# A change to a kernel

A Trainium2 kernel in Tile for eight cores. Each change is traced through the code before it is run; then its result is given, and at the end why.

## The inputs

From the reference program:

~~~python
D_MODEL = 1024
BATCH = 1
SEQ = 2048
DEPTH = 1
CHUNK = 64
N_HEADS_TOTAL = 16
HEAD_DIM = D_MODEL // N_HEADS_TOTAL
N_HEADS_A = 4
LEFT_CHUNKS = 8
BAND = (LEFT_CHUNKS + 1) * CHUNK
MAX_REL = 128
N_HEADS_B = 4
Q_BLOCK = 128
N_HEADS_C = 8
DECAY_LORA = D_MODEL // 16
AAA_LORA = D_MODEL // 16
GATE_LORA = D_MODEL // 8
WIDTH_A = N_HEADS_A * HEAD_DIM
WIDTH_B = N_HEADS_B * HEAD_DIM
WIDTH_C = N_HEADS_C * HEAD_DIM
MIX_WIDTH = WIDTH_A + WIDTH_B + WIDTH_C
COLS_A = 3 * WIDTH_A
COLS_B = 3 * WIDTH_B + N_HEADS_B
COLS_C = 3 * WIDTH_C + DECAY_LORA + AAA_LORA + GATE_LORA
IN_COLS = COLS_A + COLS_B + COLS_C
C_SPLITS = [int(s) for s in np.cumsum([WIDTH_C, WIDTH_C, WIDTH_C, DECAY_LORA, AAA_LORA])]
D_FF = ((8 * D_MODEL // 3 + 127) // 128) * 128
CONV_W = 3
RMS_EPS = 1e-6
LNX_EPS = 64e-5
NEG_INF = -1e30
kernel_name = "hybrid_chunked_fox_rwkv7_convglu"
_drawn_inputs = setup_float32
def setup_float32(seed: int = 0) -> dict:
    key = jax.random.key(0)
    ks = iter(jax.random.split(key, 32))
    nrm = lambda shape, s: jax.random.normal(next(ks), shape, jnp.float32) * s
    L = DEPTH
    return {
        "x": jax.random.normal(next(ks), (BATCH, SEQ, D_MODEL), jnp.float32),
        "mix_norm_g": 1.0 + nrm((L, D_MODEL), 0.02),
        "w_in": nrm((L, D_MODEL, IN_COLS), D_MODEL ** -0.5),
        "q_norm_a": 1.0 + nrm((L, HEAD_DIM), 0.02),
        "k_norm_a": 1.0 + nrm((L, HEAD_DIM), 0.02),
        "rel_bias": nrm((L, N_HEADS_A, 2 * MAX_REL + 1), 0.5),
        "q_norm_b": 1.0 + nrm((L, HEAD_DIM), 0.02),
        "k_norm_b": 1.0 + nrm((L, HEAD_DIM), 0.02),
        "forget_bias": 3.0 + nrm((L, N_HEADS_B), 0.5),
        "shift_mu": jax.random.uniform(next(ks), (L, COLS_C), jnp.float32),
        "w0": -2.0 + nrm((L, WIDTH_C), 0.5),
        "w2": nrm((L, DECAY_LORA, WIDTH_C), 0.5 * DECAY_LORA ** -0.5),
        "a0": nrm((L, WIDTH_C), 0.1),
        "a2": nrm((L, AAA_LORA, WIDTH_C), AAA_LORA ** -0.5),
        "g2": nrm((L, GATE_LORA, WIDTH_C), GATE_LORA ** -0.5),
        "k_k": 0.85 + nrm((L, N_HEADS_C, HEAD_DIM), 0.05),
        "k_a": 1.0 + nrm((L, N_HEADS_C, HEAD_DIM), 0.05),
        "r_k": nrm((L, N_HEADS_C, HEAD_DIM), 0.1),
        "lnx_g": 1.0 + nrm((L, WIDTH_C), 0.02),
        "lnx_b": nrm((L, WIDTH_C), 0.02),
        "w_out": nrm((L, MIX_WIDTH, D_MODEL), MIX_WIDTH ** -0.5),
        "ffn_norm_g": 1.0 + nrm((L, D_MODEL), 0.02),
        "w_up": nrm((L, D_MODEL, 2 * D_FF), D_MODEL ** -0.5),
        "conv_w": nrm((L, CONV_W, D_FF), CONV_W ** -0.5),
        "conv_b": nrm((L, D_FF), 0.02),
        "w_down": nrm((L, D_FF, D_MODEL), D_FF ** -0.5),
    }
def setup_float32(seed=0):
    import zlib
    import numpy as np
    out = dict(_drawn_inputs(seed))
    spreads = {}
    factors = {'mix_norm_g': 3.333,
     'q_norm_a': 8.0,
     'k_norm_a': 8.0,
     'rel_bias': 3.243,
     'q_norm_b': 8.0,
     'k_norm_b': 8.0,
     'w2': 2.832,
     'a0': 3.545,
     'k_k': 7.831,
     'lnx_g': 8.0,
     'lnx_b': 7.6,
     'ffn_norm_g': 3.843,
     'conv_b': 5.876}
    for name, (base, spread) in spreads.items():
        noise = np.random.default_rng([zlib.crc32(name.encode()), seed]).standard_normal(out[name].shape)
        drawn = base * np.exp(spread * noise) if base else spread * noise
        out[name] = __import__('jax').numpy.asarray(drawn.astype(out[name].dtype))
    for name, factor in factors.items():
        out[name] = (out[name] * factor).astype(out[name].dtype)
    return out
def setup_inputs():
    return {k: jnp.asarray(v).astype(jnp.bfloat16) for k, v in setup_float32(0).items()}
~~~

## The kernel

This version passes the check below. Parts that the changes do not touch are left out, as marked.

~~~python
from concourse import mybir
import concourse.bass as bass
from concourse.masks import make_identity
AF = mybir.ActivationFunctionType
OP = mybir.AluOpType
AX = mybir.AxisListType
bf = mybir.dt.bfloat16
f32 = mybir.dt.float32
NEG = -1e30
GROUPS = [list(range(8))]
EIGHT = ("core_a", "core_b", "hbm")
FOUR = ("core_a", "core_b")
def input_shard_spec():
    return {
# ... lines 15 to 20 left out
        "g2": (None, None, EIGHT),
# ... lines 22 to 27 left out
def kernel(tc, ins, outs):
    nc = tc.nc
    T = 2048
    DC = 1024
    pid = nc.partition_id()
    par = pid % 2
    hd = pid // 2
    def mm(out, l, r, start=True, stop=True):
        nc.tensor.matmul(out, l, r, start=start, stop=stop)
    x_d = ins["x"][0]
    w_in = ins["w_in"][0]
    mu_d = ins["shift_mu"][0]
    import contextlib
    est = contextlib.ExitStack()
    cst = est.enter_context(tc.sbuf_pool(name="cst", bufs=1))
    big = est.enter_context(tc.sbuf_pool(name="big", bufs=1))
    ps = est.enter_context(tc.psum_pool(name="ps", bufs=1))
    dr = est.enter_context(tc.tile_pool(name="dr", bufs=1, space=bass.MemoryType.DRAM))
    ACT = mybir.EngineType.Activation
    NOSYNC = mybir.DependencyInfo(mybir.DependencyClass.NoSync, mybir.DependencyReason.DATA)
    turn = [0]
    TAGB = {"r": 3, "s": 3, "o": 2}
    def pst(tag=None, dt=f32):
        if tag is None:
            tag = "rsorsors"[turn[0] % 8]
            turn[0] += 1
        return ps.tile([128, 512 if dt == f32 else 1024], dt, tag=tag, name="pst" + tag, bufs=TAGB[tag])
    def at(off, shape, dt, name, bufs=1):
        return big.tile(shape, dt, name=name, tag=name, offset=off, bufs=bufs)
    NF = 22
    FF = 2816
    R1, RO, R2, RD, RX = 0, 45056, 61440, 106496, 151552
    xT = at(0, [128, 8, T + 16], bf, "xT")
# ... lines 61 to 69 left out
    epsm = at(R2 + 24576, [128, T], bf, "epsm")
# ... lines 71 to 73 left out
    vrows2 = cst.tile([96, 128], bf, name="vrows2")
    grow = cst.tile([8, 128], bf, name="grow")
    lo, hi = slice(0, 64), slice(64, 128)
    def wload(eng, W, dst, width, src):
        eng.dma_start(out=W[:, :, dst:dst + width], in_=wv[:, :, src])
    def xload(h):
        for kt in range(8):
            nc.sync.dma_start(out=xT[:, kt, 16 + 1024 * h:16 + 1024 * h + 1024],
                              in_=x_d[1024 * h:1024 * h + 1024, 128 * kt:128 * kt + 128], transpose=True)
    CB = 1540
    v2 = lambda src: src.unsqueeze(0)
    SP = mybir.EngineType.SP
    with tc.manual_schedule(engines={SP}):
        xload(0)
        wload(nc.sync, Wk, 0, 64, bass.ds(hd * 64 + 256, 64))
        wload(nc.sync, Wk, 64, 64, bass.ds(hd * 64 + 768 + 256, 64))
        xload(1)
        wload(nc.sync, Wl, 0, 256, slice(CB + 1536, CB + 1792))
        wload(nc.sync, Wq, 0, 64, bass.ds(hd * 64, 64))
        wload(nc.sync, Wq, 64, 64, bass.ds(hd * 64 + 768, 64))
        nc.sync.dma_start(out=vrows2[0:8, :], in_=ins["ffn_norm_g"][0].rearrange("(k p) -> k p", p=128))
        nc.sync.dma_start(out=vrows2[8:74, :], in_=ins["conv_w"][0].rearrange("i (k p) -> (i k) p", p=128))
        nc.sync.dma_start(out=vrows2[74:96, :], in_=ins["conv_b"][0].rearrange("(k p) -> k p", p=128))
# ... lines 97 to 100 left out
    region = contextlib.ExitStack()
    region.enter_context(tc.manual_schedule(engines={ACT, DVE, PE}))
    pool_region = contextlib.ExitStack()
    pool_region.enter_context(tc.manual_schedule(engines={POOL}))
    nc.scalar.dma_start(out=grow[:], in_=ins["mix_norm_g"][0].rearrange("(k p) -> k p", p=128))
    for i, dst in ((0, 0), (1, 64)):
        wload(nc.scalar, Wrk, dst, 64, bass.ds(pid * 64 + (CB + 512 * i), 64))
    wload(nc.scalar, Wv, 0, 64, bass.ds(pid * 64 + (CB + 1024), 64))
    wload(nc.scalar, Wv, 64, 64, bass.ds(hd * 64 + 512, 64))
    wload(nc.scalar, Wv, 128, 64, bass.ds(hd * 64 + 768 + 512, 64))
    wload(nc.scalar, Wv, 192, 1, bass.ds(hd + 1536, 1))
    nc.scalar.preload_act_table_set("natural_log_exp_and_others")
    ident = cst.tile([128, 128], bf, name="ident")
    make_identity(nc, ident[:])
    for row, s_ in enumerate((mu_d[bass.ds(pid * 64, 64)], mu_d[bass.ds(pid * 64 + 512, 64)], ins["w0"][0], ins["a0"][0],
                              ins["k_k"][0, 0], ins["k_a"][0, 0], ins["r_k"][0, 0])):
        gd(out=vrows[row:row + 1, 0:64], in_=v2(s_))
    gd(out=vrows[7:9, :], in_=mu_d[1536:1792].rearrange("(k p) -> k p", p=128))
    for row, n_ in ((9, "k"), (10, "q")):
        gd(out=vrows[row:row + 1, 0:64], in_=v2(ins[n_ + "_norm_a"][0]))
        gd(out=vrows[row:row + 1, 64:128], in_=v2(ins[n_ + "_norm_b"][0]))
    w2s = cst.tile([128, 64], bf, name="w2s")
    gd(out=w2s[0:64, :], in_=ins["w2"][0])
    gd(out=w2s[64:128, :], in_=ins["a2"][0])
# ... lines 125 to 132 left out
    def level_masks(ns):
      for n in ns:
          m = cst.tile([128, 128], bf, name=f"lev{n}")
          h = n // 2
          nc.gpsimd.memset(m[:], 0.0)
          v = m[:].rearrange("p (a b) -> p a b", b=n)
          nc.gpsimd.memset(v[:, :, 0:h], 1.0)
          nc.gpsimd.affine_select(out=v, in_=v, compare_op=OP.is_ge, fill=0.0, base=-h, pattern=[[-n, 128 // n], [0, n]], channel_multiplier=1)
          nc.gpsimd.affine_select(out=v, in_=v, compare_op=OP.is_ge, fill=0.0, base=n - 1, pattern=[[n, 128 // n], [0, n]], channel_multiplier=-1)
          nc.gpsimd.tensor_tensor(m[:], m[:], ident[:], op=OP.add)
          lev[n] = m
    nc.vector.memset(xT[:, :, 0:16], 0.0)
# ... lines 145 to 155 left out
    vf = cst.tile([128, 115], f32, name="vf")
# ... lines 157 to 159 left out
    def fold(W, act=False):
        for kt in range(8):
            if act:
                nc.scalar.activation(W[:, kt, :], W[:, kt, :], AF.Copy, scale=vf[:, kt:kt + 1])
            else:
                nc.vector.tensor_scalar(W[:, kt, :], W[:, kt, :], vf[:, kt:kt + 1], None, op0=OP.mult)
# ... lines 166 to 179 left out
    ks = at(RX + 34688, [128, 1024], bf, "ks")
# ... lines 181 to 183 left out
    xres = cst.tile([128, 8, 258], bf, name="xres")
# ... lines 185 to 187 left out
    def shift(dst, src, mcol, n0, n1):
        nc.vector.tensor_scalar(dst[:, n0:n1], src[:, 1 + n0:1 + n1], vo[:, mcol - 8:mcol - 7], None, op0=OP.mult)
        nc.vector.scalar_tensor_tensor(dst[:, n0:n1], src[:, n0:n1], vf[:, mcol:mcol + 1], dst[:, n0:n1], op0=OP.mult, op1=OP.add)
    def evac_rk(tb, prk):
        c0 = 512 * tb
        rb = rinv[:, 1 + c0:513 + c0]
        hf, o = tb // 2, (tb % 2) * 512
        nc.vector.tensor_tensor(kr[64 * hf:64 * hf + 64, 1 + o:513 + o], prk[64:128, :], rb[64:128, :], op=OP.mult)
        nc.vector.tensor_tensor(rr[64 * hf:64 * hf + 64, 1 + o:513 + o], prk[0:64, :], rb[0:64, :], op=OP.mult)
        if tb == 1:
            nc.vector.tensor_copy(kr[64:128, 0:1], kr[0:64, 1024:1025])
            nc.vector.tensor_copy(rr[64:128, 0:1], rr[0:64, 1024:1025])
    def rinv_of(tb, pp):
        c0 = 512 * tb
        nc.scalar.activation(rinv[:, 1 + c0:513 + c0], pp[:], AF.Ln, scale=1.0 / 1024, bias=epsb[:, 1:2])
        nc.scalar.activation(rinv[:, 1 + c0:513 + c0], rinv[:, 1 + c0:513 + c0], AF.Exp, scale=-0.5)
    def epsm_of(tb, pp):
        nc.vector.tensor_scalar(epsm[:, 512 * tb:512 * tb + 512], pp[:], 1e-6 / 1024, 1e-12, op0=OP.mult, op1=OP.add)
    def rT_of(tb):
        c0 = 512 * tb
# ... lines 208 to 210 left out
        nc.vector.tensor_copy(rTs[tb][:], pr[:, 0:4])
    def values(tt):
        pv = pst("s")
        for kt in range(8):
            mm(pv[:, 0:193], xT[:, kt, 16 + 128 * tt:144 + 128 * tt], Wv[:, kt, :], start=(kt == 0), stop=(kt == 7))
        sc = rTs[tt // 4][:, tt % 4:tt % 4 + 1]
        nc.scalar.activation(vt[:, tt, :], pv[:, 0:64], AF.Copy, scale=sc)
        nc.scalar.activation(vAB[:, tt, :, 0:64], pv[:, 64:192].rearrange("p (a b) -> p a b", b=64), AF.Copy, scale=sc)
        nc.vector.tensor_scalar(fz[:, tt:tt + 1], pv[:, 192:193], sc, None, op0=OP.mult)
    def squares(h, dve):
        xq = at(R2, [128, 8, 1024], bf, "xq")
        for kt in range(8):
            xs = xT[:, kt, 16 + 1024 * h:1040 + 1024 * h]
# ... lines 224 to 228 left out
    def ss_mm(pp, xq, kt, i):
        mm(pp[:], ones[:], xq[:, kt, 512 * i:512 * i + 512], start=(kt == 0), stop=(kt == 7))
    def rk_mm(pp, kt, tb):
        mm(pp[:], Wrk[:, kt, :], xT[:, kt, 16 + 512 * tb:528 + 512 * tb], start=(kt == 0), stop=(kt == 7))
    def lora_mm():
        pw = [pst("s"), pst("s")]
        for i in range(2):
            proj(pw[i][:, 0:257], Wl, 128 * i, lambda kt: xT[:, kt, bass.ds(pid * 256 + 15, 257)])
        return pw
    def lora(pw):
        ro = rinv[:, bass.ds(pid * 256, 257)]
        for i in range(2):
            nc.vector.tensor_tensor(lown[:, i, :], pw[i][:, 0:257], ro, op=OP.mult)
            nc.vector.tensor_scalar(lsh[:, i, :], lown[:, i, 1:257], vo[:, 7 + i:8 + i], None, op0=OP.mult)
            nc.vector.scalar_tensor_tensor(lsh[:, i, :], lown[:, i, 0:256], vf[:, 15 + i:16 + i], lsh[:, i, :], op0=OP.mult, op1=OP.add)
# ... lines 244 to 249 left out
        with tc.collective(replica_groups=GROUPS, shared_outs=dst, sems=2) as cc:
            n_ = [cc.remote_dma_broadcast_einops(dst[i], lsh[:, i, :], remote_sem=cc.sems[i], repeat="R p c -> S p R c") for i in range(2)]
            for i in range(2):
                cc.wait_inc(cc.sems[i], n_[i], acquire=[dst[i]])
    ld = at(RD + 18432, [128, 8, 129], f32, "ld")
    av = at(RD + 22560, [128, 8, 128], bf, "av")
    def gates(q):
        pz = pst("r")
        pa_ = pst("r")
        for hf in range(2):
            cc0 = 1024 * hf + 512 * q
            mm(pz[64 * hf:64 * hf + 64, :], w2s[0:64, :], was[0:64, cc0:cc0 + 512])
# ... lines 262 to 270 stand in the diff
            eps_ap = eps_ap.rearrange("p i o t -> p i (o t)")
            mm(p2[:].rearrange("p (i t) -> p i t", t=128), blk[:], eps_ap, start=False, stop=True)
# ... lines 273 to 290 stand in the diff
        pq = pst("s")
        own = xT[:, :, 16:16 + T].rearrange("p k (i two t) -> p k i two t", two=2, t=128)
        for kt in range(8):
# ... lines 294 to 301 stand in the diff
    cl = at(RD + 26720, [128, 8, 129], f32, "cl")
    E5 = float(-0.6065306597126334)
    cm = cst.tile([128, 8], f32, name="cm")
    P = at(RD + 30848, [128, 8, 129], bf, "P")
    Pi = at(RD + 32928, [128, 8, 128], bf, "Pi")
    kq = at(RD + 34976, [128, 1024], bf, "kq")
    ksq = at(RD + 37024, [128, 1024], bf, "ksq")
    k2 = at(RD + 39072, [128, 1024], bf, "k2")
    AR = at(RD, [128, 8, 2, 128], bf, "AR")
    Bt = at(RD + 4096, [128, 8, 128], bf, "Bt")
    Kt = at(RD + 6144, [128, 8, 128], bf, "Kt")
    V = at(RD + 8192, [128, 16, 64], bf, "V")
# ... lines 314 to 319 left out
    def vmix(q):
        sl = slice(8 * q, 8 * q + 8)
        nc.gpsimd.tensor_tensor(vs1[:, sl, :], vt[:, sl, :], omr[:].unsqueeze(1).to_broadcast([128, 8, 64]), op=OP.mult)
        nc.gpsimd.tensor_tensor(vs2[:, sl, :], vt[:, sl, :], rows[:, 0:1, :].to_broadcast([128, 8, 64]), op=OP.mult)
    def vshift(q):
        vq = V[:, 8 * q:8 * q + 8, :]
        sl = slice(8 * q, 8 * q + 8)
        pv = pst("s")
        sl = slice(8 * q, 8 * q + 8)
        fl = lambda t_: t_.rearrange("p a b -> p (a b)")
        mm(pv[:], ident[:], fl(vs1[:, sl, :]), start=True, stop=False)
        mm(pv[:], shm[:], fl(vs2[:, sl, :]), start=False, stop=False)
        f0 = 64 if q == 0 else 0
        mm(pv[:, f0:], shb[:], fl(vs2[:, 8 * q - (q > 0):8 * q + 7, :]), start=False, stop=True)
        nc.scalar.activation(vq, pv[:].rearrange("p (a b) -> p a b", b=64), AF.Copy)
        m_ = vm[:, 8 * q:8 * q + 8]
        nc.vector.reduce_sum(m_, vq, axis=AX.X)
        nc.vector.tensor_scalar(m_, m_, 1.0 / 64, None, op0=OP.mult)
        nc.gpsimd.tensor_tensor(Vc[:, 8 * q:8 * q + 8, :], vq, m_.unsqueeze(2).to_broadcast([128, 8, 64]), op=OP.subtract)
    v4 = lambda t_, q: t_[:, 512 * q:512 * q + 512].rearrange("p (a b) -> p a b", b=128)
    def prep_decay(q):
        cs = slice(4 * q, 4 * q + 4)
        nc.vector.tensor_tensor_scan(cl[:, cs].rearrange("p a b -> p (a b)"), m0[:].rearrange("p a b -> p (a b)"),
                                     ld[:, cs].rearrange("p a b -> p (a b)"), 0.0, op0=OP.mult, op1=OP.add)
        nc.vector.tensor_copy(cm[:, cs], cl[:, cs, 64])
        nc.vector.tensor_tensor(cl[:, cs], cl[:, cs], cm[:, cs].unsqueeze(2).to_broadcast([128, 4, 129]), op=OP.subtract)
        nc.scalar.activation(P[:, cs], cl[:, cs], AF.Exp, scale=E5)
        nc.scalar.activation(Pi[:, cs], cl[:, cs, 1:129], AF.Exp, scale=-E5)
    def prep(q):
        cs = slice(4 * q, 4 * q + 4)
        f = slice(512 * q, 512 * q + 512)
        rn = rns[q]
        avf = av[:, cs].rearrange("p a b -> p (a b)")
        nc.gpsimd.tensor_scalar(k2[:, f], avf, vf[:, 13:14], vo[:, 5:6], op0=OP.mult, op1=OP.add)
        nc.gpsimd.tensor_tensor(k2[:, f], k2[:, f], ks[:, f], op=OP.mult)
        nc.vector.tensor_tensor(AR[:, cs, 1, :], v4(rs, q), P[:, cs, 1:129], op=OP.mult)
        nc.vector.scalar_tensor_tensor(kq[:, f], kq[:, f], float(2.0 ** 10), rn[:], op0=OP.mult, op1=OP.mult)
        nc.vector.tensor_tensor(ksq[:, f], kq[:, f], avf, op=OP.mult)
        nc.vector.tensor_tensor(Bt[:, cs], v4(ksq, q), Pi[:, cs], op=OP.mult)
        nc.vector.tensor_tensor(AR[:, cs, 0, :], v4(kq, q), P[:, cs, 0:128], op=OP.mult)
        nc.vector.tensor_tensor(Kt[:, cs], v4(k2, q), Pi[:, cs], op=OP.mult)
    def prep_late(q):
        cs = slice(4 * q, 4 * q + 4)
        f = slice(512 * q, 512 * q + 512)
        db = Dl[:, cs].unsqueeze(2).to_broadcast([128, 4, 128])
        nc.gpsimd.tensor_tensor(Bt2[:, cs], Bt[:, cs], db, op=OP.mult)
        nc.gpsimd.tensor_tensor(Kt2[:, cs], Kt[:, cs], db, op=OP.mult)
        nc.gpsimd.tensor_tensor(rk[:, f], rs[:, f], k2[:, f], op=OP.mult)
    nc.vector.memset(kA[64:128, :], -1.0)
    nc.vector.memset(kB[64:128, :], -1.0)
    pgv = pst("o", bf)
    nc.tensor.transpose(pgv[:, 0:8], grow[:], ident[0:8, 0:8])
    nc.vector.tensor_copy(vf[:, 0:8], pgv[:, 0:8])
# ... lines 373 to 383 left out
    pk = [None] * 4
# ... lines 385 to 387 left out
    epsm_of(1, ss[1])
    pgv = pst("s", bf)
    nc.vector.tensor_copy(vrows[0:7, 64:128], vrows[0:7, 0:64])
    nc.tensor.transpose(pgv[:, 0:11], vrows[:], ident[0:11, 0:11])
    nc.vector.tensor_copy(vf[:, 8:19], pgv[:, 0:11])
    nc.vector.tensor_scalar(vo[:, 0:9], vf[:, 8:17], -1.0, 1.0, op0=OP.mult, op1=OP.add)
    nc.vector.tensor_scalar(vf[:, 18:19], vf[:, 18:19], 0.125, None, op0=OP.mult)
    nc.vector.tensor_copy(rkv[0:64, 0:1], vf[0:64, 14:15])
    nc.vector.tensor_copy(rkv[64:128, 1:2], vf[64:128, 14:15])
    pk[0] = k_mm(0)
    evac_rk(0, prk[0])
    rT_of(0)
# ... lines 400 to 413 stand in the diff
    nc.gpsimd.memset(m0[:], 1.0)
    nc.gpsimd.memset(m0[:, :, 0:1], 0.0)
    nc.gpsimd.memset(Sp[:, 0, :], 0.0)
    nc.gpsimd.memset(qA[64:128, :], 0.0)
    nc.gpsimd.memset(qB[64:128, :], 0.0)
    nc.gpsimd.memset(qB[64:68, :], 1.0)
    nc.gpsimd.memset(qB[64:65, :], 0.0)
    gd(out=rows[:, 0, :], in_=mu_d[bass.ds(pid * 64 + 1024, 64)].partition_broadcast(128))
    gd(out=fb[:], in_=ins["forget_bias"][0].partition_broadcast(128))
    gd(out=rows[:, 1, :], in_=ins["lnx_g"][0].partition_broadcast(128))
    gd(out=rows[:, 2, :], in_=ins["lnx_b"][0].partition_broadcast(128))
    gd(out=g2s[:], in_=ins["g2"][0])
    gd(out=tabr[:, 511:768], in_=ins["rel_bias"][0])
# ... lines 427 to 442 left out
    nc.gpsimd.tensor_tensor(m2T[:], m2T[:], ident[:], op=OP.add)
# ... lines 444 to 447 left out
    level_masks((4, 8, 16))
# ... lines 449 to 455 left out
    nc.gpsimd.tensor_copy(maskB[:], cwide[:, bass.ds(par * (-128) + 128, 256)])
    nc.gpsimd.tensor_copy(fbf[:], fb[:])
    nc.gpsimd.tensor_scalar(omr[:], rows[:, 0, :], -1.0, 1.0, op0=OP.mult, op1=OP.add)
    nc.gpsimd.tensor_copy(tabr[:, 0:511], tabr[:, 511:512].to_broadcast([1, 511]))
# ... lines 460 to 471 left out
    share()
    prk = [pst("r"), pst("r")]
    for i in range(2):
        for kt in range(8):
            rk_mm(prk[i], kt, 2 + i)
    for i in range(2):
        c0 = 1024 + 512 * i
        for j in range(4):
            nc.sync.dma_start(out=rTs[2 + i][:, j:j + 1], in_=rinv[0:1, 1 + c0 + 128 * j:129 + c0 + 128 * j].unsqueeze(2))
    for i in range(2):
        evac_rk(2 + i, prk[i])
    for i in range(2):
# ... lines 484 to 495 stand in the diff
    rns = []
    for q in range(2):
        pn = pst("r")
        mm(pn[:], blk[:], ksq[:, 512 * q:512 * q + 512])
# ... lines 500 to 522 stand in the diff
    Bt2 = at(RD + 22656, [128, 8, 128], bf, "Bt2")
    Kt2 = at(RD + 24704, [128, 8, 128], bf, "Kt2")
    def scales():
        nc.vector.tensor_tensor(Dl[:, 0:7], cl[:, 0:7, 128], cm[:, 1:8], op=OP.add)
        nc.vector.memset(Dl[:, 7:8], 0.0)
        cmx = cst.tile([64, 1], f32, name="cmx")
        nc.vector.tensor_copy(cmx[:], cm[64:128, 0:1])
        nc.vector.tensor_tensor(Dl[0:64, 7:8], cl[0:64, 7, 128:129], cmx[:], op=OP.add)
        nc.scalar.activation(Dl[:], Dl[:], AF.Exp, scale=E5)
        nc.vector.tensor_copy(D[:, 0:8], Dl[0:64, :])
        nc.vector.tensor_copy(D[:, 8:16], Dl[64:128, :])
    Atok = at(RD + 12416, [128, 16, 2, 64], bf, "Atok")
# ... lines 535 to 544 left out
    dD = at(RX + 30592, [64, 16, 64], bf, "dD")
    Gc = at(RX + 32640, [64, 8, 64], bf, "Gc")
    Hc = at(RX + 33664, [64, 8, 64], bf, "Hc")
    b4 = lambda m_: m_[:].unsqueeze(1).to_broadcast([128, 4, 128])
    p4 = lambda p_: p_[:].rearrange("p (a b) -> p a b", b=128)
    qof = lambda grp: (grp % 2, grp // 2)
    def tok(q, k_):
# ... lines 552 to 554 left out
        for i in range(4):
            nc.tensor.transpose(pb[:, 128 * i:128 * i + 128], src(4 * q + i), ident[:])
# ... lines 557 to 559 left out
    def lm_mm(grp):
        cs = [4 * grp + i for i in range(4)]
        sl = slice(4 * grp, 4 * grp + 4)
        for j in cs:
            hs = slice(64 * (j // 8), 64 * (j // 8) + 64)
            c_ = j % 8
            pl = pst("r")
            ar = AR[hs, c_, :, :].rearrange("p a b -> p (a b)")
            mm(pl[:, 0:256], Bt[hs, c_, :], ar)
            mm(pl[:, 256:512], Kt[hs, c_, :], ar)
            lmj = LM[:, j].rearrange("p a b -> p (a b)")
            if j % 2 == 0:
                nc.vector.tensor_tensor(lmj, pl[:], lmask[:].rearrange("p a b -> p (a b)"), op=OP.mult)
            else:
                nc.scalar.activation(lmj[:, 0:256], pl[:, 0:256], AF.Copy, scale=-1.0)
                nc.scalar.activation(lmj[:, 256:512], pl[:, 256:512], AF.Copy)
                l4 = lmj.rearrange("p (a b t) -> p a b t", b=2, t=128)
                nc.gpsimd.affine_select(out=l4, in_=l4, compare_op=OP.is_ge, fill=0.0, base=-1, pattern=[[0, 2], [1, 2], [1, 128]], channel_multiplier=-1)
    def lm_fin(grp):
        cs = [4 * grp + i for i in range(4)]
        sl = slice(4 * grp, 4 * grp + 4)
        sel = nc.gpsimd.affine_select(out=LM[:, sl, 0, :], in_=LM[:, sl, 0, :], compare_op=OP.not_equal, fill=1.0, base=0, pattern=[[0, 4], [1, 128]],
                                channel_multiplier=-1)
        nc.vector.tensor_tensor(TT[:, sl], LM[:, sl, 0, :], b4(m2T), op=OP.mult)
        pb = pst("r", bf)
        for i, j in enumerate(cs):
            nc.tensor.transpose(pb[:, 128 * i:128 * i + 128], TT[:, j, :], ident[:])
        nc.scalar.activation(TN[:, sl].rearrange("p a b -> p (a b)"), pb[:, 0:512], AF.Copy)
        return sel
# ... lines 589 to 596 left out
    def level_u(n, grp, X, dve):
        sl = slice(4 * grp, 4 * grp + 4)
# ... lines 599 to 611 left out
    def mv(grp):
        cs = [4 * grp + i for i in range(4)]
        sl = slice(4 * grp, 4 * grp + 4)
# ... lines 615 to 618 left out
    def fin1(grp):
        cs = [4 * grp + i for i in range(4)]
        sl = slice(4 * grp, 4 * grp + 4)
# ... lines 622 to 625 left out
    def fin2(grp):
        cs = [4 * grp + i for i in range(4)]
        sl = slice(4 * grp, 4 * grp + 4)
# ... lines 629 to 639 left out
        nc.vector.tensor_tensor(f_(Gt[:, sl]), pg[0:64, 0:256], f_(dD[:, sl]), op=OP.add)
        nc.scalar.activation(f_(Hh[:, sl]), pg[0:64, 256:512], AF.Copy)
        nc.vector.tensor_tensor(Na[:, 2 * grp:2 * grp + 2], pN[0:64, 0:128].rearrange("p (a b) -> p a b", b=64),
                                dD[:, sl].rearrange("p (a two) b -> p a two b", two=2)[:, :, 0, :], op=OP.add)
    def pair(grp):
# ... lines 645 to 652 left out
        nc.vector.tensor_tensor(Hc[:, 2 * grp:2 * grp + 2], pc[0:64, 128:256].rearrange("p (a b) -> p a b", b=64),
                                Hh[:, 4 * grp:4 * grp + 4].rearrange("p (a two) b -> p a two b", two=2)[:, :, 1, :], op=OP.add)
    def fin3(grp):
        cs = [4 * grp + i for i in range(4)]
        sl = slice(4 * grp, 4 * grp + 4)
        hs = slice(64 * (grp // 2), 64 * (grp // 2) + 64)
# ... lines 659 to 666 left out
    def forget_a():
        nc.vector.tensor_scalar(fz[:], fz[:], fbf[:, 0:1], None, op0=OP.add)
        nc.vector.tensor_scalar(t1[:], fz[:], -1.0, None, op0=OP.mult)
        nc.vector.tensor_tensor(t1[:], t1[:], fz[:], op=OP.max)
        nc.vector.tensor_scalar(t2[:], fz[:], -1.0, 0.0, op0=OP.mult, op1=OP.max)
        nc.vector.memset(tot[:, 0:1], 0.0)
        nc.scalar.activation(t1[:], t1[:], AF.Exp, scale=-1.0)
        nc.scalar.activation(t1[:], t1[:], AF.Ln, bias=onef[:, 0:1])
    def forget_b():
        nc.vector.tensor_tensor(t1[:], t1[:], t2[:], op=OP.add)
        pc = pst("o")
        mm(pc[:, 0:16], triu[:], t1[:])
        mm(pc[:, 16:32], onef[:], t1[:])
        return pc
    def forget_c(pc):
        nc.vector.tensor_tensor_scan(tot[:, 1:17], onef[:, 0:16], pc[:, 16:32], 0.0, op0=OP.mult, op1=OP.add)
        nc.vector.tensor_tensor(t2[:], pc[:, 0:16], tot[:, 0:16], op=OP.add)
        nc.tensor.transpose(pc[0:16, 128:256], t2[:], identf[:])
    def forget_d(pc):
        nc.vector.tensor_copy(cr[:], pc[0:16, 128:256])
        for i in range(3):
            ch = cst.tile([16, 128], bf, name=f"ch{i}")
            nc.vector.tensor_copy(ch[:], cr[:])
            if i < 2:
                nc.vector.tensor_tensor(cr[:], cr[:], ch[:], op=OP.subtract)
            last_row = nc.gpsimd.dma_start(out=kB[65 + i:66 + i, :].rearrange("o (a b) -> o a b", b=128), in_=ch[:])
        return last_row
    bandr = cst.tile([128, 640], bf, name="bandr")
    e0 = ext[:]
    nc.gpsimd.dma_start(out=bandr[:], in_=bass.AP(e0.tensor, e0.offset, [[1, 128], [1, 640]]))
    band = cst.tile([128, 640], bf, name="band")
    biasA = cst.tile([128, 768], bf, name="biasA")
    def bias_a():
        nc.gpsimd.memset(biasA[:], NEG)
        for c0, c1 in ((0, 512), (512, 640)):
            pf = pst("s")
            mm(pf[:, 0:c1 - c0], flip[:], bandr[:, c0:c1])
            nc.scalar.activation(band[:, c0:c1], pf[:, 0:c1 - c0], AF.Copy)
# ... lines 705 to 780 stand in the diff
        for i in range(8):
            j = 8 * q + i
            mm(pg[:, 64 * i:64 * i + 64], gls[:, 128 * j:128 * j + 128], g2s[:])
        nc.scalar.activation(gt[:, 8 * q:8 * q + 8, :].rearrange("p a b -> p (a b)"), pg[:], AF.Copy)
    def bonus():
        pbn = pst("r")
        for c_ in range(8):
            mm(pbn[:, 2 * c_:2 * c_ + 2], rk[:, 128 * c_:128 * c_ + 128], rkv[:])
        nc.vector.tensor_copy(bon[:].rearrange("p (h c) -> p c h", h=2), pbn[:, 0:16].rearrange("p (c h) -> p c h", h=2))
        nc.gpsimd.tensor_tensor(GG[:], gt[:], r16(1), op=OP.mult)
        nc.gpsimd.tensor_tensor(BB[:], V[:], bon[:].unsqueeze(2).to_broadcast([128, 16, 64]), op=OP.mult)
        nc.gpsimd.tensor_tensor(BB[:], BB[:], r16(2), op=OP.add)
        nc.gpsimd.tensor_tensor(BB[:], BB[:], gt[:], op=OP.mult)
    def out_c(q, py):
        qs = slice(8 * q, 8 * q + 8)
# ... lines 796 to 800 left out
        b_ = yb[:, qs, :]
        nc.vector.tensor_tensor(b_, y_, s2[:, qs].unsqueeze(2).to_broadcast([128, 8, 64]), op=OP.mult)
        nc.vector.tensor_tensor(b_, b_, GG[:, qs, :], op=OP.mult)
        nc.vector.tensor_tensor(ypad[:, qs, bass.ds(par * 64, 64)], b_, BB[:, qs, :], op=OP.add)
        pb = pst("r", bf)
        for i in range(8):
            nc.tensor.transpose(pb[:, 128 * i:128 * i + 128], ypad[:, 8 * q + i, :], ident[:])
        nc.vector.tensor_copy(sendC[:, 4 * q:4 * q + 4, 2:258], pb[:].rearrange("p (a b) -> p a b", b=256))
    odd = lambda t_, q: t_[:, 8 * q:8 * q + 8, :].rearrange("p (a two) b -> p a two b", two=2)
# ... lines 810 to 831 left out
    def recurrence():
        order = (0, 1, 2, 3)
        steps = [(n, g_) for n in seq for g_ in order]
        Xn = level_x(*steps[0])
        for k_, (n, g_) in enumerate(steps):
            Xk = Xn
            if k_ + 1 < len(steps):
                Xn = level_x(*steps[k_ + 1])
            level_u(n, g_, Xk, k_ % 2 == 1)
# ... lines 841 to 847 left out
            if 15 <= k_ < 19:
                mv(order[k_ - 15])
            if n == 128:
                fin1(g_)
                if g_ > 0:
                    yield
                    fin2(g_ - 1)
                    yield
                if g_ > 1:
                    pair(g_ - 2)
# ... lines 858 to 875 left out
        state(4)
        yield
        finish(0)
        yield
        state(5)
        fin3(3)
        yield
        inner(1)
        state(6)
        yield
        outer(1)
        yield
# ... lines 888 to 893 stand in the diff
        mx = at(DO, [128, 4], f32, "mx", bufs=4)
        mb = at(DO + 128, [128, 1], bf, "mb", bufs=4)
        for b_ in range(nbank):
            bl = blocks[4 * b_:4 * b_ + 4]
            w_ = 128 * len(bl)
            pS = pst("s")
            ms = [x_ for x_ in range(len(bl)) if 4 * b_ + x_ >= m_from]
            mm(pS[:, 0:w_], q_t[:, 128 * i:128 * i + 128], k_t[:, 128 * bl[0]:128 * bl[0] + w_], start=True, stop=not ms)
            if ms:
                mo = (4 * b_ + ms[0] - m_from) * 128
                mm(pS[:, 128 * ms[0]:w_], ident[:], m_ap[:, mo:mo + w_ - 128 * ms[0]], start=False, stop=True)
            nc.vector.reduce_max(mb[:] if nbank == 1 else mx[:, b_:b_ + 1], pS[:, 0:w_], axis=AX.X)
            if b_ == nbank - 1 and nbank > 1:
                nc.vector.reduce_max(mb[:], mx[:, 0:nbank], axis=AX.X)
            yield mb
    def max_row(i, q_t, mb):
        po = pst("o")
        mm(po[0:1, 128:256], mb[:], ident[:])
        nc.vector.tensor_copy(q_t[64:65, 128 * i:128 * i + 128], po[0:1, 128:256])
        return po
    def pass2(po, i, q_t, k_t, v_t, blocks, m_ap, m_from, ycol):
# ... lines 915 to 917 left out
        def weigh(b_, bl, pT):
            for x_, kb in enumerate(bl):
                mm(po[:, 0:65], pT[:, 128 * x_:128 * x_ + 128], vAB[:, kb, v_t, :], start=(b_ == 0 and x_ == 0),
                   stop=(b_ == nbank - 1 and x_ == len(bl) - 1))
        for b_ in range(nbank):
            bl = blocks[4 * b_:4 * b_ + 4]
            w_ = 128 * len(bl)
            pS = pst("s")
            for x_, kb in enumerate(bl):
                o = pS[:, 128 * x_:128 * x_ + 128]
                g_ = 4 * b_ + x_
                mm(o, k_t[:, 128 * kb:128 * kb + 128], q_t[:, 128 * i:128 * i + 128], start=True, stop=g_ < m_from)
                if g_ >= m_from:
                    mm(o, m_ap[:, 128 * (g_ - m_from):128 * (g_ - m_from) + 128], ident[:], start=False, stop=True)
# ... lines 932 to 935 left out
            held = (b_, bl, pT)
# ... lines 937 to 943 left out
    for i in range(8):
        ab = list(range(max(0, 2 * i - 4), 2 * i + 2))
        mA = biasA[:, 128 * (6 - len(ab)):768]
        jobs.append(((i, qA, kA, ab, mA, 0), (i, qA, kA, 0, ab, mA, 0, 0)))
        ib = 7 - i
        bb = list(range(2 * ib + 2))
        jobs.append(((ib, qB, kB, bb, maskB, 2 * ib), (ib, qB, kB, 1, bb, maskB, 2 * ib, 64)))
    def attend():
        mbs, pos = {}, {}
        for t_ in range(18):
            a_ = pass1(*jobs[t_][0]) if t_ < 16 else iter(())
            c_ = pass2(pos[t_ - 2], *jobs[t_ - 2][1]) if t_ >= 2 else iter(())
            first = True
            go_a = go_c = True
            while go_a or go_c:
                r_ = next(a_, None)
                go_a = r_ is not None
                if go_a:
                    mbs[t_] = r_
                if first and 1 <= t_ < 17:
                    j_ = jobs[t_ - 1][0]
                    pos[t_ - 1] = max_row(j_[0], j_[1], mbs[t_ - 1])
# ... lines 966 to 974 stand in the diff
            d1 += 1
        else:
            next(g2, None)
            d2 += 1
    for g_ in (g1, g2):
        for _ in g_:
            pass
    pb = pst("s", bf)
    for i in range(8):
        nc.tensor.transpose(pb[:, 128 * i:128 * i + 128], yAB[:, i, :], ident[:])
    nc.vector.tensor_copy(sendAB[:, :, 2:130], pb[:].rearrange("p (a b) -> p a b", b=128))
    nc.vector.tensor_copy(sendAB[:, 1:8, 0:2], sendAB[:, 0:7, 128:130])
    region.close()
    il.close()
# ... lines 989 to 996 left out
    with tc.collective(replica_groups=GROUPS, shared_outs=[recvAB[:]], sems=1) as cc:
        (rv,) = cc.sems
        n_ = cc.remote_dma_broadcast_einops(recvAB[:], sendAB[:], remote_sem=rv, rearrange="R p S c -> S p R c")
        cc.wait_inc(rv, n_, acquire=[recvAB[:]])
    with tc.collective(replica_groups=GROUPS, shared_outs=[recvC[:]], sems=1) as cc:
        (rv,) = cc.sems
        n_ = cc.remote_dma_broadcast_einops(recvC[:], sendC[:], remote_sem=rv, rearrange="R p S c -> S p R c")
        cc.wait_inc(rv, n_, acquire=[recvC[:]])
    rAB = recvAB[:].rearrange("p (h two) c -> p h two c", two=2)
# ... lines 1006 to 1008 left out
    rC = recvC[:].rearrange("p (h two) c -> p h two c", two=2)
    nc.vector.tensor_tensor(mC[:], rC[:, :, 0, :], rC[:, :, 1, :], op=OP.add)
    wu.append(at(R2, [128, 8, 2, 1408], bf, "wu1"))
    prev = None
    dmas = []
    for s_ in range(2):
        for g_ in range(2):
            dmas.append(nc.sync.dma_start(out=wu[1][:, :, g_, 704 * s_:704 * s_ + 704],
                                          in_=wud[:, :, g_, 1408 + 704 * s_:1408 + 704 * s_ + 704]))
    wd = at(RD, [128, NF, 1024], bf, "wd")
    wdd = ins["w_down"][0].rearrange("(k p) c -> p k c", p=128)
    for s_ in range(2):
        dmas.append(nc.sync.dma_start(out=wd[:, 11 * s_:11 * s_ + 11, :], in_=wdd[:, 11 * s_:11 * s_ + 11, :]))
    for a_, b_ in zip(dmas[1:], dmas[:-1]):
        tc.add_manual_dep(a_.ins, b_.ins.name, NOSYNC, reason="load order")
    pos = [pst() for _ in range(8)]
    for c_ in range(8):
        for k_ in range(4):
            mm(pos[c_][:, 0:258], wo[:, k_, 128 * c_:128 * c_ + 128], mAB[:, k_, :], start=(k_ == 0), stop=False)
    for c_ in range(8):
        po = pos[c_]
        for k_ in range(4):
            mm(po[:, 0:258], wo[:, 4 + k_, 128 * c_:128 * c_ + 128], mC[:, k_, :], start=False, stop=(k_ == 3))
        nc.vector.tensor_tensor(x1[:, c_, :], po[:, 0:258], xres[:, c_, :], op=OP.add)
        nc.scalar.activation(h2[:, c_, :], x1[:, c_, :], AF.Copy, scale=vf[:, 19 + c_:20 + c_])
# ... lines 1034 to 1040 left out
    cw = lambda i, f_: vf[:, 27 + 22 * i + f_:28 + 22 * i + f_]
    for f_ in range(NF):
        w_ = wu[f_ // 11]
# ... lines 1044 to 1056 left out
        s_ = at(RX + 39168, [128, 256], bf, "s_", bufs=2)
        nc.scalar.activation(s_[:], c1[:], AF.Silu)
        vn = at(RX + 13376, [128, 256], f32, "vn", bufs=2)
        nc.vector.tensor_tensor(vn[:], pv[:, 0:256], r2[:, 2:258], op=OP.mult)
        nc.vector.tensor_tensor(act[:, f_, :], vn[:], s_[:], op=OP.mult)
    out = outs[0][0]
    ov = out.rearrange("(r t p) c -> p t r c", p=128, t=2)
    for tt in range(2):
        for ch in range(2):
            po = pst()
            for c_ in range(4):
                cc_ = 4 * ch + c_
                mm(po[:, 128 * c_:128 * c_ + 128], x1b[:, cc_, 2 + 128 * tt:130 + 128 * tt], ident[:], start=(c_ == 0), stop=False)
# ... lines 1070 to 1073 left out
            every = at(RO, [128, 8, 512], bf, "every", bufs=2)
# ... lines 1075 to 1080 left out
~~~

## The check

Each version is built for the chip and then run in the instruction-level simulator with its race detector on. The run must end, and the outputs must be finite and agree with the reference within bounds. A version can fail by a data race, a semaphore race, a deadlock, NaN or inf, wrong values, a read of memory that it has not written, or a refusal by the build. The simulator fills memory that was never written with NaN and refuses most reads of bytes that still belong to an earlier tile. Tile gives a tile its slot at its first write; tiles of one tag take their slots in the order in which the code first writes them, while other ready work may be reordered; a deadlock over slots is found when the kernel is built.

## Change 1, to the kernel above

~~~diff
--- before.py
+++ after.py
@@ -262,9 +262,11 @@
             mm(pa_[64 * hf:64 * hf + 64, :], w2s[64:128, :], was[64:128, cc0:cc0 + 512])
         nc.scalar.activation(ld[:, 4 * q:4 * q + 4, 1:129], pz[:].rearrange("p (a b) -> p a b", b=128), AF.Sigmoid, bias=vf[:, 10:11])
         nc.scalar.activation(av[:, 4 * q:4 * q + 4, :], pa_[:].rearrange("p (a b) -> p a b", b=128), AF.Sigmoid, bias=vf[:, 11:12])
-    def norm_ss(pp, eps_ap, tag):
+    def norm_sq(pp):
         sq = at(R2 + 36864, [128, 512], bf, "sq", bufs=2)
         nc.scalar.activation(sq[:], pp[:], AF.Square)
+        return sq
+    def norm_mm(sq, eps_ap, tag):
         p2 = pst(tag)
         mm(p2[:], blk[:], sq[:], start=True, stop=False)
         if len(eps_ap.shape) == 4:
@@ -273,18 +275,22 @@
         else:
             mm(p2[:], blk[:], eps_ap, start=False, stop=True)
         return p2
-    def norm_out(pp, p2, gcol, dstA, dstB):
+    def norm_fa(p2):
         fa = at(R2 + 32768, [128, 512], f32, "fa", bufs=2)
         nc.scalar.activation(fa[:], p2[:], AF.Ln, scale=1.0 / 64)
         nc.scalar.activation(fa[:], fa[:], AF.Exp, scale=-0.5)
+        return fa
+    def norm_out(pp, fa, gcol, dstA, dstB):
         nc.vector.scalar_tensor_tensor(dstA, pp[0:64, :], vf[0:64, gcol:gcol + 1], fa[0:64, :], op0=OP.mult, op1=OP.mult)
         nc.vector.scalar_tensor_tensor(dstB, pp[64:128, :], vf[64:128, gcol:gcol + 1], fa[64:128, :], op0=OP.mult, op1=OP.mult)
     def k_mm(tb, tag="r"):
         pk = pst(tag)
         proj(pk[:], Wk, 0, lambda kt: xT[:, kt, 16 + 512 * tb:528 + 512 * tb])
         return pk
-    def k_ss(tb, pk, tag):
-        return norm_ss(pk, epsm[:, 512 * tb:512 * tb + 512], tag)
+    def k_eps(tb):
+        return epsm[:, 512 * tb:512 * tb + 512]
+    def q_eps(j):
+        return epsm[:].rearrange("p (i two t) -> p i two t", two=2, t=128)[:, 4 * j:4 * j + 4, bass.ds(par, 1), :]
     def k_out(tb, pk, fa):
         norm_out(pk, fa, 17, kA[0:64, 512 * tb:512 * tb + 512], kB[0:64, 512 * tb:512 * tb + 512])
     def q_mm(j):
@@ -294,8 +300,6 @@
             mm(pq[:].rearrange("p (i t) -> p i t", t=128), Wq[:, kt, :],
                own[:, kt, 4 * j:4 * j + 4, bass.ds(par, 1), :].rearrange("p i o t -> p i (o t)"), start=(kt == 0), stop=(kt == 7))
         return pq
-    def q_ss(j, pq):
-        return norm_ss(pq, epsm[:].rearrange("p (i two t) -> p i two t", two=2, t=128)[:, 4 * j:4 * j + 4, bass.ds(par, 1), :], "o")
     def q_out(j, pq, fa):
         norm_out(pq, fa, 18, qA[0:64, 512 * j:512 * j + 512], qB[0:64, 512 * j:512 * j + 512])
     m0 = at(RD + 24640, [128, 4, 129], f32, "m0")
@@ -400,14 +404,14 @@
     pk[1] = k_mm(1)
     evac_rk(1, prk[1])
     rT_of(1)
-    fa0 = k_ss(0, pk[0], "r")
+    fa0 = norm_mm(norm_sq(pk[0]), k_eps(0), "r")
     xq = squares(1, (0, 2, 4, 6, 7))
     values(0)
     values(1)
-    fa1 = k_ss(1, pk[1], "r")
-    k_out(0, pk[0], fa0)
+    fa1 = norm_mm(norm_sq(pk[1]), k_eps(1), "r")
+    k_out(0, pk[0], norm_fa(fa0))
     values(2)
-    k_out(1, pk[1], fa1)
+    k_out(1, pk[1], norm_fa(fa1))
     values(3)
     nc.gpsimd.memset(ld[:, :, 0:1], 0.0)
     nc.gpsimd.memset(vAB[:, :, :, 64:65], 1.0)
@@ -484,12 +488,16 @@
         epsm_of(2 + i, ss[i])
     for tt in range(4, 7):
         values(tt)
+    pk[2] = k_mm(2, "o")
     for q in range(2):
+        f = slice(512 * q, 512 * q + 512)
         shift(ks, kr, 9, 512 * q, 512 * q + 512)
-        nc.vector.tensor_scalar(kq[:, 512 * q:512 * q + 512], ks[:, 512 * q:512 * q + 512], vf[:, 12:13], None, op0=OP.mult)
-        nc.vector.tensor_tensor(ksq[:, 512 * q:512 * q + 512], kq[:, 512 * q:512 * q + 512], kq[:, 512 * q:512 * q + 512], op=OP.mult)
+        nc.vector.tensor_scalar(kq[:, f], ks[:, f], vf[:, 12:13], None, op0=OP.mult)
+        nc.vector.tensor_tensor(ksq[:, f], kq[:, f], kq[:, f], op=OP.mult)
     values(7)
-    values(8)
+    sq2 = norm_sq(pk[2])
+    pk[3] = k_mm(3, "o")
+    sq3 = norm_sq(pk[3])
     vmix(0)
     gates(0)
     gates(1)
@@ -500,23 +508,25 @@
         rn = at(R2 + 20480, [128, 512], f32, "rn", bufs=2)
         nc.vector.tensor_scalar(rn[:], pn[:], 1e-24, float(2.0 ** 20), op0=OP.max, op1=OP.mult)
         rns.append(rn)
-    values(9)
+    values(8)
     for n0 in (0, 512):
         shift(rs, rr, 8, n0, n0 + 512)
+    values(9)
     back = nc.scalar.preload_act_table_set("natural_log_exp_and_others")
     for rn in rns:
         nc.scalar.activation(rn[:], rn[:], AF.Ln)
     for rn in rns:
         nc.scalar.activation(rn[:], rn[:], AF.Exp, scale=-0.5)
+    prep_decay(0)
     values(10)
     values(11)
-    prep_decay(0)
+    prep_decay(1)
+    p2 = norm_mm(sq2, k_eps(2), "r")
+    p3 = norm_mm(sq3, k_eps(3), "r")
+    fk2 = norm_fa(p2)
+    fk3 = norm_fa(p3)
     values(12)
     values(13)
-    prep_decay(1)
-    values(14)
-    values(15)
-    vmix(1)
     pool_region.close()
     Dl = cst.tile([128, 8], f32, name="Dl")
     D = cst.tile([64, 16], f32, name="D")
@@ -705,76 +715,17 @@
         nc.gpsimd.memset(band[0:64, 576:640], NEG)
         nc.gpsimd.memset(band[64:128, 0:64], NEG)
         nc.gpsimd.tensor_copy(biasA[:, bass.ds(par * 128, 640)], band[:])
-    seq = (4, 8, 16, 32, 64, 128)
-    prep(0)
-    forget_a()
-    pk[2] = k_mm(2, "s")
-    prep(1)
-    lm_mm(0)
-    fpc = forget_b()
-    pk[3] = k_mm(3, "s")
-    scales()
-    fk = k_ss(2, pk[2], "o")
-    lm_mm(1)
-    forget_c(fpc)
-    lm_fin(0)
-    k_out(2, pk[2], fk)
-    rows_in = forget_d(fpc)
-    fk = k_ss(3, pk[3], "o")
-    lm_mm(2)
-    pq0 = q_mm(0)
-    lm_fin(1)
-    k_out(3, pk[3], fk)
-    fq = q_ss(0, pq0)
-    vshift(0)
-    lm_mm(3)
-    pq1 = q_mm(1)
-    lm_fin(2)
-    q_out(0, pq0, fq)
-    fq = q_ss(1, pq1)
-    vshift(1)
-    last = lm_fin(3)
-    q_out(1, pq1, fq)
-    bias_a()
-    pgv = pst("s", bf)
-    nc.tensor.transpose(pgv[:, 0:96], vrows2[:], ident[0:96, 0:96])
-    nc.vector.tensor_copy(vf[:, 19:115], pgv[:, 0:96])
-    il = contextlib.ExitStack()
-    il.enter_context(tc.issue_after(last.ins))
-    prep_late(0)
-    prep_late(1)
-    nc.gpsimd.tensor_tensor(dD[:], ident[0:64, 0:64].unsqueeze(1).to_broadcast([64, 16, 64]),
-                            D[:].unsqueeze(2).to_broadcast([64, 16, 64]), op=OP.mult)
-    level_masks((32, 64, 128))
-    nc.gpsimd.tensor_copy(xres[:], xT[:, :, bass.ds(pid * 256 + 14, 258)])
-    wo = at(RO, [128, 8, 1024], bf, "wo")
-    wod = ins["w_out"][0]
-    wl = []
-    wl.append(nc.sync.dma_start(out=wo[0:64, 0:4, :], in_=wod[0:256, :].rearrange("(h p) c -> p h c", p=64)))
-    wl.append(nc.sync.dma_start(out=wo[64:128, 0:4, :], in_=wod[256:512, :].rearrange("(h p) c -> p h c", p=64)))
-    wl.append(nc.sync.dma_start(out=wo[:, 4:8, :], in_=wod[512:1024, :].rearrange("(h p) c -> p h c", p=128)))
-    wud = ins["w_up"][0].rearrange("(k p) (g c) -> p k g c", p=128, g=2)
-    wu = [at(R1, [128, 8, 2, 1408], bf, "wu0")]
-    for s_ in range(2):
-        for g_ in range(2):
-            wl.append(nc.sync.dma_start(out=wu[0][:, :, g_, 704 * s_:704 * s_ + 704], in_=wud[:, :, g_, 704 * s_:704 * s_ + 704]))
-    tc.add_manual_dep(wl[0].ins, rows_in.ins.name, mybir.DependencyInfo(mybir.DependencyClass.Sync, mybir.DependencyReason.DATA), reason="small loads first")
-    for a_, b_ in zip(wl[1:], wl[:-1]):
-        tc.add_manual_dep(a_.ins, b_.ins.name, NOSYNC, reason="load order")
     GG = at(RD + 26752, [128, 16, 64], bf, "GG")
     BB = at(RD + 28800, [128, 16, 64], bf, "BB")
     gt = at(RD + 30848, [128, 16, 64], bf, "gt")
     ysq = at(RD + 32896, [128, 16, 64], bf, "ysq")
     yb = at(RD + 34944, [128, 16, 64], bf, "yb")
     ypad = at(RD + 36992, [128, 16, 128], bf, "ypad")
-    nc.gpsimd.memset(ypad[:], 0.0)
     s2 = cst.tile([128, 16], f32, name="s2")
     sendC = at(R2 + 28672, [128, 8, 258], bf, "sendC")
     sendAB = at(R2 + 32800, [128, 8, 130], bf, "sendAB")
     recvC = at(R2 + 34880, [128, 8, 258], bf, "recvC")
     recvAB = at(R2 + 39008, [128, 8, 130], bf, "recvAB")
-    nc.gpsimd.memset(sendC[:, 0, 0:2], 0.0)
-    nc.gpsimd.memset(sendAB[:, 0, 0:2], 0.0)
     r16 = lambda i_: rows[:, i_:i_ + 1, :].to_broadcast([128, 16, 64])
     def gate_mm(q):
         pg = pst("r")
@@ -888,6 +839,78 @@
         finish(1)
         nc.vector.tensor_copy(sendC[:, 1:8, 0:2], sendC[:, 0:7, 256:258])
         yield
+    seq = (4, 8, 16, 32, 64, 128)
+    prep(0)
+    values(14)
+    values(15)
+    prep(1)
+    lm_mm(0)
+    lm_mm(1)
+    vmix(1)
+    pq0 = q_mm(0)
+    lm_fin(0)
+    forget_a()
+    k_out(2, pk[2], fk2)
+    lm_mm(2)
+    lm_fin(1)
+    scales()
+    pq1 = q_mm(1)
+    k_out(3, pk[3], fk3)
+    fpc = forget_b()
+    lm_mm(3)
+    lm_fin(2)
+    sq0 = norm_sq(pq0)
+    vshift(0)
+    forget_c(fpc)
+    sq1 = norm_sq(pq1)
+    last = lm_fin(3)
+    steps = recurrence()
+    next(steps)
+    p2 = norm_mm(sq0, q_eps(0), "o")
+    rows_in = forget_d(fpc)
+    fa0 = norm_fa(p2)
+    next(steps)
+    next(steps)
+    p2 = norm_mm(sq1, q_eps(1), "o")
+    q_out(0, pq0, fa0)
+    fa1 = norm_fa(p2)
+    next(steps)
+    next(steps)
+    vshift(1)
+    q_out(1, pq1, fa1)
+    next(steps)
+    next(steps)
+    bias_a()
+    pgv = pst("s", bf)
+    nc.tensor.transpose(pgv[:, 0:96], vrows2[:], ident[0:96, 0:96])
+    nc.vector.tensor_copy(vf[:, 19:115], pgv[:, 0:96])
+    next(steps)
+    next(steps)
+    il = contextlib.ExitStack()
+    il.enter_context(tc.issue_after(last.ins))
+    prep_late(0)
+    prep_late(1)
+    nc.gpsimd.tensor_tensor(dD[:], ident[0:64, 0:64].unsqueeze(1).to_broadcast([64, 16, 64]),
+                            D[:].unsqueeze(2).to_broadcast([64, 16, 64]), op=OP.mult)
+    level_masks((32, 64, 128))
+    nc.gpsimd.tensor_copy(xres[:], xT[:, :, bass.ds(pid * 256 + 14, 258)])
+    wo = at(RO, [128, 8, 1024], bf, "wo")
+    wod = ins["w_out"][0]
+    wl = []
+    wl.append(nc.sync.dma_start(out=wo[0:64, 0:4, :], in_=wod[0:256, :].rearrange("(h p) c -> p h c", p=64)))
+    wl.append(nc.sync.dma_start(out=wo[64:128, 0:4, :], in_=wod[256:512, :].rearrange("(h p) c -> p h c", p=64)))
+    wl.append(nc.sync.dma_start(out=wo[:, 4:8, :], in_=wod[512:1024, :].rearrange("(h p) c -> p h c", p=128)))
+    wud = ins["w_up"][0].rearrange("(k p) (g c) -> p k g c", p=128, g=2)
+    wu = [at(R1, [128, 8, 2, 1408], bf, "wu0")]
+    for s_ in range(2):
+        for g_ in range(2):
+            wl.append(nc.sync.dma_start(out=wu[0][:, :, g_, 704 * s_:704 * s_ + 704], in_=wud[:, :, g_, 704 * s_:704 * s_ + 704]))
+    tc.add_manual_dep(wl[0].ins, rows_in.ins.name, mybir.DependencyInfo(mybir.DependencyClass.Sync, mybir.DependencyReason.DATA), reason="small loads first")
+    for a_, b_ in zip(wl[1:], wl[:-1]):
+        tc.add_manual_dep(a_.ins, b_.ins.name, NOSYNC, reason="load order")
+    nc.gpsimd.memset(ypad[:], 0.0)
+    nc.gpsimd.memset(sendC[:, 0, 0:2], 0.0)
+    nc.gpsimd.memset(sendAB[:, 0, 0:2], 0.0)
     def pass1(i, q_t, k_t, blocks, m_ap, m_from):
         nb = len(blocks)
         nbank = (nb + 3) // 4
@@ -966,9 +989,9 @@
                 first = False
                 go_c = next(c_, 0) is None
                 yield
-    n1, n2 = 62, 60
+    n1, n2 = 53, 60
     d1 = d2 = 0
-    g1, g2 = recurrence(), attend()
+    g1, g2 = steps, attend()
     while d1 < n1 or d2 < n2:
         if d1 * n2 <= d2 * n1 and d1 < n1 or d2 >= n2:
             next(g1, None)
~~~

### Trace

1. The hunks in order:
   - `norm_ss` splits into `norm_sq` (Square into `sq`, 2 bufs) and `norm_mm` (PSUM tile of a given tag).
   - `norm_out` gives its Ln/Exp to `norm_fa` (`fa`, 2 bufs). `k_eps` and `q_eps` replace `k_ss` and `q_ss`.
   - The first two k blocks use the new calls.
   - `pk[2]` and `pk[3]` are made early, in tag "o". `sq2` and `sq3` are taken early, and values(8..15), `prep_decay` and `vmix(1)` move.
   - The block from `prep(0)` to the weight loads moves below `recurrence`, and nine `next(steps)` calls are threaded through it. The late Pool work and its memsets move with it.
   - `n1` falls from 62 to 53, and `g1` becomes the started generator.

2. The split helpers. `norm_sq(pp)` returns the tile that `mm(p2[:], blk[:], sq[:], start=True, stop=False)` reads. The second matmul adds `eps_ap` with `start=False`. `q_eps` gives the four-dimensional view that `len(eps_ap.shape) == 4` catches. Operand types and partitions match the old body: Square reads PSUM on ScalarE, and the matmul operands are bf16 in SBUF. Closed.

3. First k blocks, tag "r" with three slots. Is there a cycle with `pk[0]`, `pk[1]` and two norm results? The fourth tile needs a release while the first three are held. ScalarE's order is Square(pk0), values evacuations, Square(pk1), Ln(p2_0). No entry up to Ln(p2_0) needs the second norm matmul. The values evacuations use "s" and precede it. Ln(p2_0) therefore runs while TensorE waits, and its slot comes free. No cycle.

4. Tag "o", two slots. `pk[2] = k_mm(2, "o")` and `pk[3] = k_mm(3, "o")` fill both. The next visible "o" tile is `pc` in `forget_b`, written after `k_out(2, pk[2], fk2)` and `k_out(3, pk[3], fk3)`. Between them come values ("s"), gates ("r"), pn ("r"), the norm results ("r"), lm ("r") and q_mm ("s"). `fpc` takes the first freed slot. `norm_mm(sq0, q_eps(0), "o")` takes the other while `fpc` waits for `forget_d`. The second q norm follows `forget_d`, which frees `fpc`. `max_row` and pass 2 come later. The count never passes two.

5. Tag "s", three slots. After values(15), `pq0` and `pq1` hold two, and `vshift(0)` uses the third and evacuates it. `vshift(1)` follows `q_out(0, pq0, fa0)`, so two slots are available. `bias_a` and `pgv` come after `q_out(1)`. Does the started recurrence hold "s" tiles? The lines of `level_x` and `level_u` are left out. The printed `pst` calls of the recurrence-side helpers (among them `lm_mm`, `lm_fin`, `bonus`, `out_c`) use "r", and nothing printed puts "s" there. No cycle in what is printed.

6. SBUF rings. `sq2` and `sq3` occupy both `sq` buffers from before `gates` until the two `norm_mm` calls, with no third `sq` between; `sq0` and `sq1` come afterwards. `fk2` and `fk3` occupy both `fa` buffers until `k_out(2)` and `k_out(3)`. The next `norm_fa` comes after both. Then `q_out(0)` precedes `fa1`. Closed.

7. Are the moved reads already written? `k_eps(2)` and `k_eps(3)` read `epsm` columns 1024 to 2047, written by `epsm_of(2 + i, ss[i])` before values(4). `norm_fa` for blocks 2 and 3 stands after the natural-log table preload. `prep(0)` needs `rns[0]`, whose Ln and Exp precede it, and `P`/`Pi` from `prep_decay(0)`. `forget_a` reads all of `fz`, and values(15) precedes it. `vmix(1)` reads `vt` blocks 8 to 15, complete by then. `scales` follows both decay scans.

8. Values(14) and (15) now come after `prep(0)`, which first writes AR, Bt and Kt at RD. Could `Wv` or `vt` lie in RD..RD+8192, so that those writes wait on values(15)? Their placement is left out. `Wk`, `Wq` and `xT` were read after `prep(0)` before the change, but `Wv` was not. No printed overlap exists, so the question stays as a residual.

9. Overlays of the moved memsets. `fa` spans R2+32768..36864 and `sq` spans R2+36864..38912; `sendAB` starts at 32800 and `recvC` at 34880. The `at()` calls now come before the q uses of `fa`. A slot is taken at first write, though, and `nc.gpsimd.memset(sendAB[:, 0, 0:2], 0.0)` comes after `q_out(1)`. `sendC` starts at 28672, exactly where `epsm` ends (24576+4096). `ypad` at RD+36992..41088 covers `ksq` and `k2`. The last read of `k2` is `rk` in `prep_late`, which precedes the `ypad` memset in code. `GG`, `BB`, `gt` and `yb` are first written in later recurrence steps, after the reads of `cl`, `P` and `kq`. Closed.

10. `Bt2` at RD+22656..24704 overlays `av` (22560..24608) and a little of `m0` (24640..26704). `Kt2` at 24704..26752 overlays `m0` and 32 bytes of `cl` (from 26720). `prep` last reads `av`, `prep_decay` reads `m0`, and `scales` last reads `cl`. All come before `prep_late`. Closed.

11. Nine steps before `prep_late` and `level_masks((32, 64, 128))`. The level list is n=4 for k=0..3, 8 for 4..7, 16 for 8..11 and 32 from 12. With at least one yield per k, the ninth `next` ends at k=8 at the latest, and its prefetch goes no further than `steps[9]`, which has n=16. `lev[4]`, `lev[8]` and `lev[16]` come from the earlier `level_masks((4, 8, 16))`. If `level_x` or `level_u` reads a mask, these suffice. `mv` begins at `15 <= k_ < 19`, and fin work needs n=128. The `tok` calls, which may read `Bt2`/`Kt2`, are in left-out lines; six calls at k=9..14 would fit just before `mv`, but this cannot be confirmed.

12. The first step needs TT, TN and LM for group 0, and prefetch reaches group 1. All four `lm_fin` calls precede `next(steps)`. `last` is set before `issue_after(last.ins)`. The generator closes over `seq`, `GG` and the send tiles, all bound before use, and its local `steps` does not collide with the outer one. `vshift(1)` completes `V` after five steps, ahead of `mv`.

13. Ends of the stream. `rows_in` is bound before `tc.add_manual_dep(wl[0].ins, ...)`, so weight loads still wait on it. The `xres` copy still precedes the `wu0` load over `xT`. Leftover generator steps drain in `for g_ in (g1, g2)`, so 53 affects interleaving only.

14. Forecast: slot order, overlays and producers all close on printed lines. The riskiest new access is the early recurrence against masks and `Bt2`/`Kt2` written afterwards; the level order keeps masks within n=16 and the printed `mv` bound puts its work at k=15. The remaining doubt is the unseen `tok` placement and the home of `Wv`. A pass is expected.

Verdict before the run: it passes the check (chance of passing: 77 in 100).

### Result

The version passed the check.

## Why change 1 passed

A near version read memory that it had not written, or went out of bounds:

~~~text
concourse.bass_interp.WorkerFailure: Worker process crashed during simulation: 6 (exit code 1), 7 (exit code 1), 8 (exit code 1)
Worker 6 raised RuntimeError: Attempt to read data for sbuf tensor vt_223 (id: 47) accessed memory that's partially uninitialized
(The other workers' errors are in this exception's `raised`, and on stderr.)
~~~

From that version to this one:

~~~diff
--- before.py
+++ after.py
@@ -528,5 +528,4 @@
     values(12)
     values(13)
-    vmix(1)
     pool_region.close()
     Dl = cst.tile([128, 8], f32, name="Dl")
@@ -848,4 +847,5 @@
     lm_mm(0)
     lm_mm(1)
+    vmix(1)
     pq0 = q_mm(0)
     lm_fin(0)
~~~

The place that could most easily have broken is the Pool read in `vmix`. `vmix(1)` reads `vt[:, sl, :]` with `sl = slice(8 * q, 8 * q + 8)`, that is, blocks 8 to 15 of `vt`. Those blocks are written one at a time by `values(tt)`, through `nc.scalar.activation(vt[:, tt, :], pv[:, 0:64], AF.Copy, scale=sc)`.

Change 1 moves `values(14)` and `values(15)` from before `pool_region.close()` to after `prep(0)`. It also moves `vmix(1)` below them, after `lm_mm(1)`, so all eight blocks have their writer earlier in the code.

The near version left `vmix(1)` directly after `values(13)`. There blocks 14 and 15 had no earlier writer, and Tile derives its waits from accesses already traced, so no wait could cover them. The message names `vt_223` as "partially uninitialized", which fits six of eight blocks being written. It does not name the reading instruction, but `vmix(1)` is the only line that the two versions place differently.

The rule comes from the message and the check: a Pool read like the one in `vmix` needs an earlier write of every byte that it reads. `vshift(1)` then reads `vs1` and `vs2`, still after `vmix(1)`.

On a chip. No chip run of this version is shown, and a pass in the simulator leaves that open.

The trace in hindsight. The forecast was right. Step 7 decided it: "`vt` blocks 8 to 15, complete by then" is the order that the near version broke, though it got one clause and no loop over the blocks. Step 4's "The count never passes two" holds on the printed lines, but left-out lines of the started recurrence could also take "o" tiles, so there it was unproved, not wrong. Steps 5, 8 and 11 rested on left-out lines: the PSUM use of `level_x` and `level_u`, the home of `Wv`, and the `tok` calls. The pass settles in the simulator that none of these fails. No step's conclusion is false. Step 9's "covers `ksq` and `k2`" is loose: `k2` runs from RD+39072 to RD+41120, so `ypad` leaves its last 32 bytes uncovered, and `ypad` also overlays the last 32 bytes of `kq`, which `prep` has read by then.

To carry over. When a change splits or moves a run of per-block writers, list the blocks each later slice reads and check that every one has its writer earlier in the code, on whichever engine the reader runs.
